# A change to a kernel

A Trainium2 kernel in Tile for eight cores. Each change is traced through the code before it is run; then its result is given, and at the end why.

## The inputs

From the reference program:

~~~python
D_MODEL = 2048
BATCH = 1
SEQ = 256
DEPTH = 1
CTX_LEN = 256
GRID_W = 64
MLA_HEADS = 8
MLA_Q_RANK = 512
MLA_KV_RANK = 512
MLA_NOPE = 128
MLA_ROPE = 64
MLA_V = 128
MLA_QK = MLA_NOPE + MLA_ROPE
ROPE_BASE = 10000.0
Q_BLOCK = 128
DN_HEADS = 8
DN_DK = 128
DN_DV = 128
DN_CONV = 3
DN_CHUNK = 64
FFN_HIDDEN = 5504
FFN_CONV = 3
EPS = 1e-6
IN_SPLITS = (MLA_Q_RANK, MLA_KV_RANK, MLA_ROPE,
             DN_HEADS * DN_DK, DN_HEADS * DN_DK, DN_HEADS * DN_DV, DN_HEADS * DN_DV,
             2 * DN_HEADS, 2 * DN_HEADS, D_MODEL, D_MODEL)
IN_WIDTH = sum(IN_SPLITS)
kernel_name = 'hybrid_mla_gdn_convglu_dit'
_drawn_inputs = setup_float32
def setup_float32(seed: int = 0) -> dict:
    key = jax.random.key(0)
    ks = jax.random.split(key, 32)
    L, D, H = DEPTH, D_MODEL, DN_HEADS
    f32 = jnp.float32
    def nrm(i, shape, scale):
        return jax.random.normal(ks[i], shape, f32) * scale
    def gain(i, n):
        return 1.0 + 0.01 * jax.random.normal(ks[i], (L, n), f32)
    dt = jnp.exp(jax.random.uniform(ks[20], (L, 2, H), f32, math.log(1e-3), math.log(1e-1)))
    dt_bias = dt + jnp.log(-jnp.expm1(-dt))
    a_log = jnp.log(jax.random.uniform(ks[21], (L, 2, H), f32, 1.0, 16.0))
    return {
        'x': nrm(0, (BATCH, SEQ, D), 1.0),
        'c': nrm(1, (BATCH, D), 1.0),
        'ctx': nrm(2, (BATCH, CTX_LEN, D), 1.0),
        'c_ctx': nrm(3, (D,), 1.0),
        'w_ada': nrm(4, (L, D, 6 * D), 0.5 * D ** -0.5),
        'b_ada': nrm(5, (L, 6 * D), 0.01),
        'norm_mix': gain(6, D),
        'w_in': nrm(7, (L, D, IN_WIDTH), D ** -0.5),
        'q_a_norm': gain(8, MLA_Q_RANK),
        'w_q_b': nrm(9, (L, MLA_Q_RANK, MLA_HEADS * MLA_QK), MLA_Q_RANK ** -0.5),
        'kv_a_norm': gain(10, MLA_KV_RANK),
        'w_kv_b': nrm(11, (L, MLA_KV_RANK, MLA_HEADS * (MLA_NOPE + MLA_V)), MLA_KV_RANK ** -0.5),
        'q_norm': gain(12, MLA_QK),
        'k_norm': gain(13, MLA_QK),
        'w_o_mla': nrm(14, (L, MLA_HEADS * MLA_V, D), (MLA_HEADS * MLA_V) ** -0.5),
        'dn_conv': nrm(15, (L, DN_CONV, DN_HEADS * (2 * DN_DK + DN_DV)), DN_CONV ** -0.5),
        'dn_a_log': a_log,
        'dn_dt_bias': dt_bias,
        'dn_o_norm': gain(16, DN_DV),
        'w_o_dn': nrm(17, (L, DN_HEADS * DN_DV, D), (DN_HEADS * DN_DV) ** -0.5),
        'w_out': nrm(18, (L, D, D), D ** -0.5),
        'norm_ffn': gain(19, D),
        'w_ffn_up': nrm(22, (L, D, 2 * FFN_HIDDEN), D ** -0.5),
        'ffn_conv': nrm(23, (L, FFN_CONV, FFN_HIDDEN), FFN_CONV ** -0.5),
        'w_ffn_down': nrm(24, (L, FFN_HIDDEN, D), FFN_HIDDEN ** -0.5),
    }
def setup_float32(seed=0):
    import zlib
    import numpy as np
    out = dict(_drawn_inputs(seed))
    spreads = {}
    factors = {'ctx': 3.594,
     'b_ada': 5.844,
     'norm_mix': 8.0,
     'q_a_norm': 29.332,
     'w_q_b': 4.249,
     'kv_a_norm': 30.094,
     'q_norm': 24.539,
     'k_norm': 28.008,
     'dn_a_log': 2.811,
     'dn_o_norm': 33.951,
     'norm_ffn': 37.729}
    for name, (base, spread) in spreads.items():
        noise = np.random.default_rng([zlib.crc32(name.encode()), seed]).standard_normal(out[name].shape)
        drawn = base * np.exp(spread * noise) if base else spread * noise
        out[name] = jnp.asarray(drawn.astype(out[name].dtype))
    for name, factor in factors.items():
        out[name] = (out[name] * factor).astype(out[name].dtype)
    return out
def setup_inputs():
    return {k: jnp.asarray(v).astype(jnp.bfloat16) for k, v in setup_float32(0).items()}
~~~

## The kernel

This version passes the check below. Parts that the changes do not touch are left out, as marked.

~~~python
import numpy as np
from contextlib import ExitStack
from concourse import mybir, bass
F32 = mybir.dt.float32
F16 = mybir.dt.float16
BF = mybir.dt.bfloat16
I32 = mybir.dt.int32
AF = mybir.ActivationFunctionType
OP = mybir.AluOpType
AX = mybir.AxisListType
# ... lines 11 to 23 stand in the diff
def input_shard_spec():
    return {}
def _masks():
    p = np.arange(128)[:, None]
    f = np.arange(128)[None, :]
    q, g = p % 64, np.arange(64)[None, :]
    same = (p // 64) == (f // 64)
    m = {}
    m["ident"] = p == f
# ... lines 33 to 50 left out
def _rope():
    out = np.zeros((128, 2, 2, 64), np.float32)
    inv = 10000.0 ** (-np.arange(16, dtype=np.float32) / 16)
    for t in range(2):
        tok = t * 128 + np.arange(128)
        for half, pos in ((0, tok // 64), (1, tok % 64)):
            ang = pos[:, None].astype(np.float32) * inv[None, :]
# ... lines 58 to 63 left out
def kernel(tc, ins, outs):
    with ExitStack() as es:
        es.enter_context(tc.manual_schedule(engines={mybir.EngineType.SP}))
        _body(tc, ins, outs, es)
def _body(tc, ins, outs, es):
    nc = tc.nc
    V, A, P, G = nc.vector, nc.scalar, nc.tensor, nc.gpsimd
    big = es.enter_context(tc.sbuf_pool(name="big", bufs=1))
    pp = es.enter_context(tc.psum_pool(name="ps", bufs=8))
    def ps(shape, dt=F32):
        t = pp.tile([128, 512], F32, name="ps", tag="ps")
        n = int(np.prod(shape[1:]))
        if dt == F32:
            v = t[:, 0:n]
        else:
            v = t[:].bitcast(dt)[:, 0:n]
        if len(shape) == 3:
            v = v.rearrange("p (a b) -> p a b", a=shape[1])
        elif len(shape) == 4:
            v = v.rearrange("p (a b c) -> p a b c", a=shape[1], b=shape[2])
        return v
# ... lines 85 to 87 left out
    free = [(0, ARENA)]
    live = []
# ... lines 90 to 99 left out
    def alloc(n, end):
        n = (n + 31) // 32 * 32
        small = n <= KB or end >= 90
        for i in (range(len(free) - 1, -1, -1) if small else range(len(free))):
            o, m = free[i]
            if m >= n:
# ... lines 106 to 112 left out
                live.append((end, off, n))
                return off
        raise RuntimeError(f"arena full at stage {stage[0]} for {n}: free {free}, live {sorted(live, key=lambda x: -x[2])[:40]}")
    def enter(n):
        stage[0] = n
        for e in [x for x in live if x[0] < n]:
            live.remove(e)
            release(e[1], e[2])
        for k in [k for k in rot if rot[k][2] < n]:
            del rot[k]
    def T(shape, dt, name=None, tag=None, bufs=1, end=None):
        cnt[0] += 1
        n = int(np.prod(shape[1:])) * (4 if dt in (F32, I32) else 2)
        if end is None:
            end = stage[0] if name is None else ENDS.get(name, 99)
        assert end >= stage[0], (name, end, stage[0])
        if tag is not None:
            if tag not in rot:
                rot[tag] = [[alloc(n, end) for _ in range(bufs)], 0, end]
            offs, i, _ = rot[tag]
            rot[tag][1] = i + 1
            off = offs[i % len(offs)]
        else:
            off = alloc(n, end)
        return big.tile(shape, dt, name=name or f"t{cnt[0]}", offset=off)
    def ag(out, in_, pattern="R p f -> S p R f"):
        with tc.collective(replica_groups=GROUP, shared_outs=[out], sems=1) as cc:
            (r,) = cc.sems
            inc = cc.remote_dma_broadcast_einops(out, in_, remote_sem=r, repeat=pattern)
            cc.wait_inc(r, inc, acquire=[out])
    A.preload_act_table_set("exp_and_others")
    pid = nc.sync.partition_id()
# ... lines 145 to 149 left out
    ddec = nc.inline_tensor(_decay_masks(), name="cdec")
    drope = nc.inline_tensor(_rope(), name="crope")
    crow = T([32, 128], BF, "crow")
    A.dma_start(out=crow[0:16, :], in_=ins["c_ctx"].rearrange("(k p) -> k p", p=128))
    A.dma_start(out=crow[16:32, :], in_=ins["c"][0].rearrange("(k p) -> k p", p=128))
    ncm = sum(mk[n].shape[1] for n in names)
    cm = T([128, ncm], F16, "cm")
    A.dma_start(out=cm[:, 0:128], in_=dmask[:, 0:128])
# ... lines 158 to 161 left out
    vr = T([32, 128], BF, "vr")
    V.memset(vr[:], 0.0)
    A.dma_start(out=vr[0:2, :], in_=ins["norm_mix"][0].rearrange("(k p) -> k p", p=128)[bass.ds(pida * 2, 2), :])
    bada = ins["b_ada"][0].rearrange("(s k p) -> s k p", s=6, p=128)
    for t in range(2):
        A.dma_start(out=vr[2 + 6 * t:8 + 6 * t, :], in_=bada[:, bass.ds(pida * 2 + t, 1), :].rearrange("s k p -> (s k) p"))
    A.dma_start(out=vr[14:16, :], in_=ins["norm_ffn"][0].rearrange("(k p) -> k p", p=128)[bass.ds(pida * 2, 2), :])
    vb = T([128, 544], BF, "vb")
    A.dma_start(out=vb[:, 512:528], in_=ins["dn_a_log"][0].rearrange("d h -> (d h)").partition_broadcast(128))
    A.dma_start(out=vb[:, 528:544], in_=ins["dn_dt_bias"][0].rearrange("d h -> (d h)").partition_broadcast(128))
    vr2 = T([32, 128], BF, "vr2")
    vr3 = T([32, 128], BF, "vr3")
    G.memset(vr3[:], 0.0)
# ... lines 175 to 181 stand in the diff
    xsrc = [ins["ctx"][0][0:128, :], ins["ctx"][0][128:256, :], ins["x"][0][0:128, :], ins["x"][0][128:256, :]]
    for t in range(4):
        SP.dma_start(out=xin[t][:], in_=xsrc[t])
    for kh in range(2):
        for s in range(2):
            SP.dma_start(out=wada1[:, kh * 8:kh * 8 + 8, s, :], in_=wav[:, kh * 8:kh * 8 + 8, s, bass.ds(pid * 256, 256)])
    SP.dma_start(out=cm[:, 128:], in_=dmask[:, 128:])
    idH = M["ident"]
    idF_ = T([128, 128], F32, "idF_")
# ... lines 191 to 193 left out
    for n in ("negLmF", "negLmB", "blk", "sel0", "sel1", "LcF", "LcB"):
        t_ = T([128, M[n].shape[1]], F32, n if n in ENDS else "f" + n)
        G.tensor_copy(t_[:], M[n])
        MF[n] = t_[:]
    idB = T([128, 128], BF, "idB")
    V.tensor_copy(idB[:], idH)
    mh = T([128, 16], F32, "mh")
    G.memset(mh[:], -0.5)
    ones = T([128, 128], F32, "ones")
    G.memset(ones[:], 1.0)
    onesb = T([128, 1], BF, "onesb")
    G.memset(onesb[:], 1.0)
    def rsq(out, in_):
        n = in_.shape[-1]
        G.tensor_tensor(out=out, in0=in_, in1=mh[:, 0:n], op=OP.pow)
    ct32 = T([32, 128], F32, "ct32")
    A.activation(ct32[:], crow[:], AF.Tanh, scale=0.5)
    V.tensor_scalar(out=ct32[:], in0=ct32[:], scalar1=0.5, scalar2=0.5, op0=OP.mult, op1=OP.add)
    csil = T([32, 128], F16, "csil")
    V.tensor_tensor(out=csil[:], in0=ct32[:], in1=crow[:], op=OP.mult)
    pct = ps([128, 32], F16)
    P.transpose(pct, csil[:], M["ident"][0:32, 0:32])
    cT = T([128, 32], F16, "cT")
    V.tensor_copy(cT[:], pct)
    pvt = ps([128, 32], BF)
    P.transpose(pvt, vr[:], idB[0:32, 0:32])
    vT = T([128, 32], F32, "vT")
    V.tensor_copy(vT[:], pvt)
    b1 = T([128, 2], F32, "b1")
    V.tensor_scalar(out=b1[:], in0=vT[:, 3:15:6], scalar1=1.0, scalar2=None, op0=OP.add)
    sst = T([128, 4], F32, "sst")
# ... lines 225 to 232 stand in the diff
        V.tensor_scalar(out=sst[:, t:t + 1], in0=sst[:, t:t + 1], scalar1=1.0 / 2048, scalar2=EPS, op0=OP.mult, op1=OP.add)
        rsq(rx[:, t:t + 1], sst[:, t:t + 1])
        V.tensor_scalar(out=xh[:], in0=xin[t][:], scalar1=rx[:, t:t + 1], scalar2=None, op0=OP.mult)
        for b in range(2):
            pt = ps([128, 8, 128], F16)
            for k in range(8):
                P.transpose(pt[:, k, :], xh[:, (b * 8 + k) * 128:(b * 8 + k + 1) * 128], idH)
            dst = xT[:, b * 8:b * 8 + 8, t * 128:(t + 1) * 128]
            if b == 0:
                V.tensor_copy(dst, pt)
            else:
                A.copy(dst, pt)
    enter(1)
    pads = [[ps([128, 2]) for t in range(2)] for s in range(2)]
    cTv = cT[:].rearrange("p (w k) -> p w k", w=2)
    for kh in range(2):
        for s in range(2):
            for t in range(2):
                for k in range(kh * 8, kh * 8 + 8):
                    P.matmul(pads[s][t], lhsT=wada1[:, k, s, t * 128:(t + 1) * 128], rhs=cTv[:, :, k], start=(k == 0), stop=(k == 15))
    pay1 = T([128, 2, 2, 2], F32, "pay1")
    for t in range(2):
        V.tensor_scalar(out=pay1[:, 0, t, :], in0=pads[1][t], scalar1=b1[:, t:t + 1], scalar2=vT[:, t:t + 1], op0=OP.add, op1=OP.mult)
        V.tensor_scalar(out=pay1[:, 1, t, :], in0=pads[0][t], scalar1=vT[:, 2 + 6 * t:3 + 6 * t], scalar2=None, op0=OP.add)
    ev1 = T([128, 8, 8], F32, "ev1")
    win = ins["w_in"][0].rearrange("(k p) n -> p k n", p=128)
    wdk = T([128, 16, 128], BF, "wdk")
    wtk = T([128, 16, 96], BF, "wtk")
    wlt = T([128, 16, 128], BF, "wlt")
    wdv = T([128, 16, 128], BF, "wdv")
    wdq = T([128, 16, 128], BF, "wdq")
    wz = T([128, 16, 128], BF, "wz")
    wga = T([128, 16, 2, 256], BF, "wga")
    G.tensor_copy(wdk[0:1, :, 0:1], pay1[0:1, 0, 0, 0:1].unsqueeze(1).to_broadcast([1, 16, 1]))
    def ld_win(w_, c0, n, src):
        for kq in range(4):
            SP.dma_start(out=w_[:, kq * 4:kq * 4 + 4, c0:c0 + n], in_=win[:, kq * 4:kq * 4 + 4, bass.ds(src, n)])
    oQ, oK, oV, oZ = 1088, 2112, 3136, 4160
    oDA, oGA, oGB = 5184, 5216, 7264
    ld_win(wdk, 0, 128, pid * 128 + oK)
    SP.dma_start(out=vr2[0:4, :], in_=ins["q_a_norm"][0].rearrange("(k p) -> k p", p=128))
    SP.dma_start(out=vr2[4:8, :], in_=ins["kv_a_norm"][0].rearrange("(k p) -> k p", p=128))
    SP.dma_start(out=vr2[8:17, :], in_=ins["dn_conv"][0].rearrange("t (j r p) -> (t j) r p", j=3, p=128)[:, bass.ds(pid, 1), :].rearrange("a r p -> (a r) p"))
    ld_win(wtk, 64, 32, oDA)
    ld_win(wtk, 0, 64, 1024)
    ld_win(wlt, 0, 128, pid * 128)
    cdec = T([128, 4, 64], BF, "cdec")
    SP.dma_start(out=cdec[:], in_=ddec[:, :].rearrange("p (a b) -> p a b", a=4))
    ld_win(wdv, 0, 128, pid * 128 + oV)
    ld_win(wdq, 0, 128, pid * 128 + oQ)
    wq = T([128, 4, 192], BF, "wq")
    wkv = T([128, 4, 256], BF, "wkv")
    SP.dma_start(out=wkv[:], in_=ins["w_kv_b"][0].rearrange("(r p) n -> p r n", p=128)[:, :, bass.ds(pid * 256, 256)])
    SP.dma_start(out=wq[:], in_=ins["w_q_b"][0].rearrange("(r p) n -> p r n", p=128)[:, :, bass.ds(pid * 192, 192)])
    rope = T([128, 2, 2, 64], F32, "rope")
    SP.dma_start(out=rope[:], in_=drope[:, :].rearrange("p (t a b) -> p t a b", t=2, a=2))
    SP.dma_start(out=vb[:, 0:192], in_=ins["q_norm"][0].partition_broadcast(128))
    SP.dma_start(out=vb[:, 192:384], in_=ins["k_norm"][0].partition_broadcast(128))
    SP.dma_start(out=vb[:, 384:512], in_=ins["dn_o_norm"][0].partition_broadcast(128))
    ld_win(wz, 0, 128, pid * 128 + oZ)
    for i in range(2):
        for kq in range(4):
            SP.dma_start(out=wga[:, kq * 4:kq * 4 + 4, i, :], in_=win[:, kq * 4:kq * 4 + 4, bass.ds(pid * 256 + (oGA, oGB)[i], 256)])
    xs = T([128, 2, 256], BF, "xs")
    SP.dma_start(out=xs[:], in_=ins["x"][0].rearrange("(t p) n -> p t n", p=128)[:, :, bass.ds(pid * 256, 256)])
    for j in range(6):
        n = 128 if j < 5 else 48
        SP.dma_start(out=vr3[3 * j:3 + 3 * j, 0:n], in_=ins["ffn_conv"][0][:, bass.ds(pid * 688 + j * 128, n)])
    wom = T([128, 8, 256], BF, "wom")
# ... lines 302 to 315 stand in the diff
                A.activation(o, i, AF.Identity, scale=s1, bias=s2)
            elif q == 6:
                G.tensor_scalar(out=o, in0=i, scalar1=s1, scalar2=s2, op0=OP.mult, op1=OP.add)
            else:
# ... lines 320 to 330 stand in the diff
    V.tensor_scalar(out=vF[:, 8:17], in0=pv2[:, 8:17], scalar1=0.5, scalar2=None, op0=OP.mult)
    V.tensor_copy(vF[:, 0:8], pv2[:, 0:8])
    lsc = T([128, 1], F32, "lsc")
    V.tensor_copy(lsc[:], vF[:, bass.ds(pidv, 1)])
    padk = T([128, 2, 258], F16, "padk")
    padv = T([128, 2, 258], F16, "padv")
    padq = T([128, 1, 258], F16, "padq")
    for t_ in (padk, padv, padq):
        V.memset(t_[:, :, 0:1], 0.0)
        V.memset(t_[:, :, 257:258], 0.0)
    cdg = T([128, 9, 128], F16, "cdg")
    for q in (1, 2, 0):
        for j in range(3):
            G.tensor_scalar(out=cdg[:, 3 * q + j, :], in0=idH, scalar1=vF[:, 8 + 3 * j + q:9 + 3 * j + q], scalar2=None, op0=OP.mult)
    def conv_silu(padt, n, q, out):
# ... lines 346 to 362 stand in the diff
    kt = T([128, 512], F16, "kt")
    vt = T([128, 512], F16, "vt")
    qt = T([128, 256], F16, "qt")
    krf = T([128, 4, 64], F32, "krf")
    dadb = T([128, 4, 32], F32, "dadb")
    zt = T([128, 2, 128], F32, "zt")
    evl = T([128, 8, 512], F16, "evl")
    evs = T([128, 8, 4], F32, "evs")
    bS = T([128, 2, 4], F32, "bS")
# ... lines 372 to 382 left out
    VK = T([128, 2, 4, 2, 128], F16, "VK")
    KE = T([128, 2, 4, 128], F16, "KE")
    ide = T([128, 2, 4, 2, 128], F16, "ide")
    nrm = T([128, 8], F32, "nrm")
    rn = T([128, 8], F32, "rn")
    eg = T([128, 8], F32, "eg")
    beg = T([128, 8], F32, "beg")
    een = T([128, 8], F32, "een")
# ... lines 391 to 399 stand in the diff
        p = ps([128, 4])
        for t in range(4):
            P.matmul(p[:, t:t + 1], lhsT=lsq[:, t * 128:(t + 1) * 128], rhs=onesb[:], start=True, stop=True)
        lss = T([128, 4], F32, "lss")
        V.tensor_copy(lss[:], p)
        with tc.collective(replica_groups=GROUP, shared_outs=[evl[:], evs[:]], sems=1) as cc:
            (r,) = cc.sems
            inc = cc.remote_dma_broadcast_einops(evl[:], latp[:], remote_sem=r, repeat="R p f -> S p R f")
            inc += cc.remote_dma_broadcast_einops(evs[:], lss[:], remote_sem=r, repeat="R p f -> S p R f")
            cc.wait_inc(r, inc, acquire=[evl[:], evs[:]])
        yield
    def z_done(p, t):
        A.copy(zt[:, t, :], p)
# ... lines 413 to 419 stand in the diff
    def gates():
        for i in range(2):
# ... lines 422 to 428 stand in the diff
                            V.tensor_scalar(out=tg[:, i], in0=tg[:, i], scalar1=0.5, scalar2=0.5, op0=OP.mult, op1=OP.add)
                        yield
    mod = T([128, 3, 2], F32, "mod")
    g2b = T([128, 256], F32, "g2b")
    wa2 = {}
    def ada2(s_, i):
        w = wa2[s_]
        if s_ < 5:
            p = ps([128, 2])
            for ct in range(2):
                for k in range(16):
                    P.matmul(p[:, ct:ct + 1], lhsT=w[:, k, ct * 128:(ct + 1) * 128], rhs=cT[:, 16 + k:17 + k], start=(k == 0), stop=(k == 15))
                if ct == 0:
                    yield
            V.tensor_tensor(out=mod[:, i, :], in0=p, in1=vT[:, 2 + s_:14 + s_:6], op=OP.add)
            if s_ == 4:
                V.scalar_tensor_tensor(out=mod[:, 2, :], in0=mod[:, 2, :], scalar=1.0, in1=vT[:, 14:16], op0=OP.add, op1=OP.mult)
        else:
            p = ps([128, 256])
            for k in range(16):
                P.matmul(p, lhsT=cT[:, 16 + k:17 + k].to_broadcast([128, 128]), rhs=w[:, k, :], start=(k == 0), stop=(k == 15))
                if k == 7:
                    yield
            V.tensor_tensor(out=g2b[:], in0=p, in1=bg2[:], op=OP.add)
        yield
    def chain(*gs):
        for g in gs:
            yield from g
    def mat(tag="nm", bufs=14):
        return T([128, 4, 64], F16, tag=tag, bufs=bufs, end=4)[:]
    def mm8(l, r):
        p = ps(B4)
        for t in range(4):
            for h in H:
                P.matmul(p[h, t, :], lhsT=l[h, t, :], rhs=r[h, t, :], start=True, stop=True)
        return p
    def tr8(x):
        p = ps(B4, F16)
        for t in range(4):
            for h in H:
                P.transpose(p[h, t, :], x[h, t, :], M["id64"][h, :])
        return p
    def evac(p, e, add=None):
        o = mat()
        if add is not None:
            V.tensor_tensor(out=o, in0=p, in1=add, op=OP.add)
        elif e == 0:
            A.copy(o, p)
# ... lines 477 to 479 left out
    st = [dict(), dict()]
    def sq_norm(src, n, c0):
# ... lines 482 to 485 left out
    def dn_k():
        conv_silu(padk, 2, 1, kt[:].rearrange("p (a b) -> p a b", a=2))
        ksq = T([128, 512], BF, "ksq")
        A.activation(ksq[:], kt[:], AF.Square)
        yield
        p = ps([128, 4, 128], F16)
        for t in range(4):
            P.transpose(p[:, t, :], kt[:, t * 128:(t + 1) * 128], idH)
        pn = sq_norm(ksq, 4, 0)
        V.tensor_scalar(out=nrm[:, 0:4], in0=pn, scalar1=EPS, scalar2=None, op0=OP.add)
        rsq(rn[:, 0:4], nrm[:, 0:4])
        V.tensor_tensor(out=Kt[:], in0=p, in1=bc(rn[:, 0:4], [128, 4, 128]), op=OP.mult)
# ... lines 498 to 501 left out
        A.copy(KT[:], p)
        yield
    def dn_gate():
        dsel = T([128, 4, 4], F32, "dsel")
        V.tensor_copy(dsel[:].rearrange("p x t -> p t x").unsqueeze(3), dadb[:].rearrange("p t (x h) -> p t x h", h=8)[:, :, :, bass.ds(pidv, 1)])
        dta = T([128, 2, 4], F32, "dta")
        V.tensor_tensor(out=dta[:], in0=dsel[:, 0:2, :], in1=asel[:, 2:4].unsqueeze(2).to_broadcast([128, 2, 4]), op=OP.add)
        dn_ = T([128, 2, 4], F32, "dn_")
        V.scalar_tensor_tensor(out=dn_[:], in0=dta[:], scalar=-1.0, in1=dta[:], op0=OP.mult, op1=OP.min)
        A.activation(dn_[:], dn_[:], AF.Exp)
        A.activation(dn_[:], dn_[:], AF.Ln, bias=1.0)
        V.scalar_tensor_tensor(out=gS[:], in0=dta[:], scalar=0.0, in1=dn_[:], op0=OP.max, op1=OP.add)
        V.scalar_tensor_tensor(out=gS[:], in0=gS[:], scalar=-1.0, in1=nea[:].unsqueeze(2).to_broadcast([128, 2, 4]), op0=OP.mult, op1=OP.mult)
        ab = T([128, 2, 4], F32, "ab")
        V.scalar_tensor_tensor(out=ab[:], in0=dsel[:, 2:4, :], scalar=-1.0, in1=dsel[:, 2:4, :], op0=OP.mult, op1=OP.min)
        A.activation(ab[:], ab[:], AF.Exp)
        num = T([128, 2, 4], F32, "num")
        V.tensor_scalar(out=num[:], in0=dsel[:, 2:4, :], scalar1=0.0, scalar2=None, op0=OP.is_ge)
        V.tensor_tensor(out=bS[:], in0=ab[:], in1=num[:], op=OP.max)
        V.tensor_scalar(out=ab[:], in0=ab[:], scalar1=1.0, scalar2=None, op0=OP.add)
        V.reciprocal(ab[:], ab[:])
        V.tensor_tensor(out=bS[:], in0=bS[:], in1=ab[:], op=OP.mult)
        V.tensor_scalar(out=nb[:], in0=bS[:], scalar1=-1.0, scalar2=None, op0=OP.mult)
        yield
    def decay(d, lat):
        n = 2 if lat else 4
        p = ps([128, n, 64])
        g = gS[:, d, 4 - n:4]
        P.matmul(p, lhsT=idB[:], rhs=cdec[:, (2 if lat else 0) + d, :].unsqueeze(1).to_broadcast([128, n, 64]), start=True, stop=False)
# ... lines 531 to 534 left out
        P.matmul(p, lhsT=MF["negLmF" if d == 0 else "negLmB"], rhs=bc(g, [128, n, 64]), start=False, stop=True)
# ... lines 536 to 563 left out
        V.tensor_tensor(out=een[:], in0=gc[:, 1, :], in1=gc[:, 0, :], op=OP.add)
        A.activation(een[:], een[:], AF.Exp)
        V.tensor_tensor(out=beg[:], in0=eg[:], in1=nb[:].rearrange("p d t -> p (d t)"), op=OP.mult)
# ... lines 567 to 615 left out
    def dn_vq():
# ... lines 617 to 619 left out
        qsq = T([128, 256], BF, "qsq")
# ... lines 621 to 633 left out
        V.tensor_scalar(out=nrm[:, 4:6], in0=pn, scalar1=128.0, scalar2=128.0 * EPS, op0=OP.mult, op1=OP.add)
# ... lines 635 to 637 left out
        V.tensor_tensor(out=Qt[:], in0=pq, in1=bc(rn[:, 4:6], [128, 2, 128]), op=OP.mult)
# ... lines 639 to 659 left out
    def dn_scan():
# ... lines 661 to 675 left out
        for th in range(2):
# ... lines 677 to 703 left out
        S = [None, None]
        for i in range(7):
            for d in range(2):
# ... lines 707 to 713 left out
                s_ = T([128, 128], F16, tag=f"S{d}", bufs=7, end=4)
# ... lines 715 to 737 left out
        V.tensor_scalar(out=oss[:], in0=oss[:], scalar1=1.0 / 128, scalar2=EPS, op0=OP.mult, op1=OP.add)
# ... lines 739 to 748 left out
    def z_gate():
        thz = T([128, 2, 128], F32, "thz")
        A.activation(thz[:], zt[:], AF.Tanh, scale=0.5)
        V.scalar_tensor_tensor(out=zt[:], in0=thz[:], scalar=1.0, in1=zt[:], op0=OP.add, op1=OP.mult)
        V.scalar_tensor_tensor(out=zt[:], in0=zt[:], scalar=0.5, in1=vb[:, 384:512].unsqueeze(1).to_broadcast([128, 2, 128]), op0=OP.mult, op1=OP.mult)
        yield
    def mla():
        lsum = T([128, 2, 4], F32, "lsum")
        V.tensor_reduce(out=lsum[:], in_=evs[:].rearrange("p (x r) t -> p x t r", x=2), axis=AX.X, op=OP.add)
        V.tensor_scalar(out=lsum[:], in0=lsum[:], scalar1=1.0 / 512, scalar2=EPS, op0=OP.mult, op1=OP.add)
# ... lines 759 to 767 left out
        for t in range(4):
            p = ps([128, 256])
            for r in range(4):
                P.matmul(p, lhsT=evl[:, 4 + r, t * 128:(t + 1) * 128], rhs=wkv[:, r, :], start=(r == 0), stop=(r == 3))
            A.activation(mjk[:, 0:64], krf[:, t, :], AF.Square, accum_out=sk[:, t:t + 1])
            A.activation(mjk[:, 0:128], p[:, 0:128], AF.Square, accum_out=su[:, t:t + 1])
            V.tensor_copy(kvs[:, t, :], p)
            if t >= 2:
                p = ps([128, 192])
                for r in range(4):
                    P.matmul(p, lhsT=evl[:, r, t * 128:(t + 1) * 128], rhs=wq[:, r, :], start=(r == 0), stop=(r == 3))
                A.activation(mjk[:], p, AF.Square, accum_out=sq_[:, t - 2:t - 1])
# ... lines 780 to 784 left out
        V.tensor_tensor(out=arg[:, 0:4], in0=arg[:, 0:4], in1=su[:], op=OP.mult)
        V.tensor_tensor(out=arg[:, 0:4], in0=arg[:, 0:4], in1=sk[:], op=OP.add)
        V.tensor_tensor(out=arg[:, 4:6], in0=arg[:, 4:6], in1=sq_[:], op=OP.add)
        V.tensor_scalar(out=arg[:, 0:4], in0=arg[:, 0:4], scalar1=1.0 / 192, scalar2=EPS, op0=OP.mult, op1=OP.add)
        V.tensor_scalar(out=arg[:, 4:6], in0=arg[:, 4:6], scalar1=1.0 / 192, scalar2=None, op0=OP.mult)
# ... lines 790 to 792 left out
        for t in range(4):
            A.activation(vv[:, t, :], kvs[:, t, 128:256], AF.Copy, scale=skv[:, t:t + 1])
        yield
        skr = T([128, 4], F32, "skr")
        V.tensor_tensor(out=skr[:], in0=skv[:], in1=rr[:, 0:4], op=OP.mult)
# ... lines 798 to 801 left out
        def do_rope(dst, src):
            m1 = T([128, 2, 64], F32, tag="rp1", bufs=2, end=4)
            m2 = T([128, 2, 64], F32, tag="rp2", bufs=2, end=4)
            V.tensor_tensor(out=m1[:], in0=src, in1=rope[:, :, 0, :], op=OP.mult)
            for a in range(2):
                V.tensor_tensor(out=m2[:].rearrange("p t (h a f) -> p t h a f", h=2, a=2)[:, :, :, a, :],
                                in0=src.rearrange("p t (h a f) -> p t h a f", h=2, a=2)[:, :, :, 1 - a, :],
                                in1=rope[:, :, 1, :].rearrange("p t (h a f) -> p t h a f", h=2, a=2)[:, :, :, a, :], op=OP.mult)
            V.tensor_tensor(out=dst, in0=m1[:], in1=m2[:], op=OP.add)
        for t in range(2, 4):
            V.scalar_tensor_tensor(out=kr_[:, t - 2, :], in0=krf[:, t, :], scalar=rr[:, t:t + 1], in1=vb[:, 320:384], op0=OP.mult, op1=OP.mult)
            V.scalar_tensor_tensor(out=qr_[:, t - 2, :], in0=qs[:, t - 2, 128:192], scalar=rr[:, 2 + t:3 + t], in1=vb[:, 128:192], op0=OP.mult, op1=OP.mult)
        yield
        for t in range(4):
            V.scalar_tensor_tensor(out=kn[:, t, 0:128], in0=kvs[:, t, 0:128], scalar=skr[:, t:t + 1], in1=vb[:, 192:320], op0=OP.mult, op1=OP.mult)
        for t in range(2):
            V.scalar_tensor_tensor(out=kn[:, t, 128:192], in0=krf[:, t, :], scalar=rr[:, t:t + 1], in1=vb[:, 320:384], op0=OP.mult, op1=OP.mult)
# ... lines 819 to 821 left out
        for t in range(2):
            V.scalar_tensor_tensor(out=qn[:, t, 0:128], in0=qs[:, t, 0:128], scalar=rr[:, 4 + t:5 + t], in1=vb[:, 0:128], op0=OP.mult, op1=OP.mult)
# ... lines 824 to 830 left out
        A.copy(kTn[:], p.rearrange("p a b -> p (a b)"))
# ... lines 832 to 840 left out
        A.copy(qTn[:], p[:, 0].rearrange("p a b -> p (a b)"))
        V.tensor_copy(qTr[:], p[0:64, 1].rearrange("p a b -> p (a b)"))
        yield
        SC = 192.0 ** -0.5
        PT = T([128, 4, 2, 128], BF, "PT")
        prs, sms = [], []
        for t in range(2):
            p = ps([128, 512])
            P.matmul(p, lhsT=qTn[:, t * 128:(t + 1) * 128], rhs=kTn[:], start=True, stop=False)
            P.matmul(p, lhsT=qTr[:, t * 128:(t + 1) * 128], rhs=kTr[:], start=False, stop=True)
# ... lines 851 to 857 stand in the diff
            sms.append(sm)
            yield
        for t in range(2):
            V.reciprocal(sms[t][:], sms[t][:])
            prb = T([128, 512], BF, tag="prb", bufs=2, end=4)
            V.tensor_scalar(out=prb[:], in0=prs[t][:], scalar1=sms[t][:], scalar2=None, op0=OP.mult)
            pt = ps([128, 4, 128], BF)
            for j in range(4):
                P.transpose(pt[:, j, :], prb[:, j * 128:(j + 1) * 128], idB[:])
            if t == 0:
                V.tensor_copy(PT[:, :, t, :], pt)
            else:
                A.copy(PT[:, :, t, :], pt)
# ... lines 871 to 874 left out
        A.copy(ymT[:], pym)
        ag(evm[:], ymT[:])
        yield
    mm0 = T([128, 2, 256], F32, "mm0")
    evm = T([128, 8, 256], BF, "evm")
    evd = T([128, 8, 256], BF, "evd")
    ymT = T([128, 256], BF, "ymT")
    ydT = T([128, 256], BF, "ydT")
    def merge_mla():
        for ct in range(2):
            pm = ps([128, 256])
            for r in range(8):
                P.matmul(pm, lhsT=wom[:, r, ct * 128:(ct + 1) * 128], rhs=evm[:, r, :], start=(r == 0), stop=(r == 7))
            V.tensor_tensor(out=mm0[:, ct, :], in0=tg[:, 0, ct, :], in1=pm, op=OP.mult)
            yield
    def run(g, n=99):
        for _ in range(n):
# ... lines 892 to 908 stand in the diff
    A.activation(nea[:], asel[:, 0:2], AF.Exp)
    K = dn_k()
    run(tokp(wtk, 96, 0, tok_done(0)))
    run(K, 1)
    run(tokp(wtk, 96, 1, tok_done(1)))
    run(K, 1)
    run(tokp(wtk, 96, 2, tok_done(2)))
    run(tokp(wtk, 96, 3, tok_done(3)))
# ... lines 917 to 928 stand in the diff
    run(lat_send())
    run(sysm, 1)
    run(dv, 1)
    run(dn_cum())
    run(inv, 1)
    run(dv, 1)
    run(inv, 1)
    run(dv, 1)
    run(inv, 1)
    run(dv, 1)
    run(inv, 1)
    A.preload_act_table_set("exp_and_others")
    run(vq, 1)
# ... lines 942 to 1011 stand in the diff
    for ct in range(2):
        pm = ps([128, 256])
        for r in range(8):
            P.matmul(pm, lhsT=wod[:, r, ct * 128:(ct + 1) * 128], rhs=evd[:, r, :], start=(r == 0), stop=(r == 7))
        m1 = T([128, 256], F32, tag="mg", bufs=2)
        V.tensor_tensor(out=m1[:], in0=tg[:, 1, ct, :], in1=pm, op=OP.mult)
        mrg = T([128, 256], BF, f"mrg{ct}")
        V.tensor_tensor(out=mrg[:], in0=m1[:], in1=mm0[:, ct, :], op=OP.add)
# ... lines 1020 to 1025 stand in the diff
        for t in range(2):
            P.transpose(pxs[:, ct, t, :], xs[:, t, ct * 128:(ct + 1) * 128], idB[:])
    xsT = T([128, 2, 256], F32, "xsT")
    V.tensor_copy(xsT[:], pxs.rearrange("p a t b -> p a (t b)"))
    x1T = T([128, 2, 256], F32, "x1T")
    pay6 = [T([128, 262], BF, f"pay6{ct}") for ct in range(2)]
    sq6 = T([128, 2, 256], BF, "sq6")
    ev6 = []
    pw = [ps([128, 256]) for _ in range(2)]
    for b in range(2):
        for ct in range(2):
            for r in range(8):
                P.matmul(pw[ct], lhsT=wot[:, r * 2 + b, ct * 128:(ct + 1) * 128], rhs=ev5[b][:, r, :], start=(b == 0 and r == 0), stop=(b == 1 and r == 7))
    ps6 = ps([128, 2, 2])
    for ct in range(2):
        V.scalar_tensor_tensor(out=x1T[:, ct, :], in0=pw[ct], scalar=mod[:, 0, ct:ct + 1], in1=xsT[:, ct, :], op0=OP.mult, op1=OP.add)
        A.activation(sq6[:, ct, :], x1T[:, ct, :], AF.Square)
        V.tensor_scalar(out=pay6[ct][:, 0:256], in0=x1T[:, ct, :], scalar1=mod[:, 2, ct:ct + 1], scalar2=None, op0=OP.mult)
        V.tensor_copy(pay6[ct][:, 256:257], mod[:, 1, ct:ct + 1])
        V.tensor_copy(pay6[ct][:, 257:258], mod[:, 1, ct:ct + 1])
        for t in range(2):
            P.matmul(ps6[:, ct, t:t + 1], lhsT=sq6[:, ct, t * 128:(t + 1) * 128], rhs=onesb[:], start=True, stop=True)
        V.tensor_copy(pay6[ct][:, 258:260], ps6[:, ct, :])
        V.tensor_tensor(out=pay6[ct][:, 260:262], in0=ps6[:, ct, :], in1=pay6[ct][:, 258:260], op=OP.subtract)
        e = T([128, 8, 262], BF, f"ev6{ct}")
        ag(e[:], pay6[ct][:])
        ev6.append(e)
    px1 = ps([128, 2, 2, 128])
    for t in range(2):
        for ct in range(2):
            P.transpose(px1[:, t, ct, :], x1T[:, ct, t * 128:(t + 1) * 128], idF)
    x1t = T([128, 2, 256], F32, "x1t")
    V.tensor_copy(x1t[:], px1.rearrange("p t c b -> p t (c b)"))
    ss2 = T([128, 2], F32, "ss2")
    ss4 = T([128, 2, 4], F32, "ss4")
    for ct in range(2):
        V.tensor_reduce(out=ss4[:, ct, :], in_=ev6[ct][:, :, 258:262].rearrange("p r c -> p c r"), axis=AX.X, op=OP.add)
    V.tensor_reduce(out=ss2[:], in_=ss4[:].rearrange("p c (h t) -> p t c h", h=2), axis=AX.XY, op=OP.add)
    V.tensor_scalar(out=ss2[:], in0=ss2[:], scalar1=1.0 / 2048, scalar2=EPS, op0=OP.mult, op1=OP.add)
# ... lines 1065 to 1069 left out
        V.tensor_scalar(out=r2b[:, t, :], in0=ones[:], scalar1=r2[:, t:t + 1], scalar2=None, op0=OP.mult)
# ... lines 1071 to 1073 left out
    wdv_ = ins["w_ffn_down"][0].rearrange("(r q) n -> q r n", r=8)
    G.tensor_copy(wdn[0:1, :, :, 0:1], ev6[0][0:1, 0, 0:48].rearrange("p (j r) -> p j r", j=6).unsqueeze(3))
    for j in range(6):
        n = 128 if j < 5 else 48
        for rh in range(2):
            SP.dma_start(out=wdn[0:n, j, rh * 4:rh * 4 + 4], in_=wdv_[j * 128:j * 128 + n, rh * 4:rh * 4 + 4, bass.ds(pid * 256, 256)])
    acts = []
    for j in range(6):
        n = 128 if j < 5 else 48
        pgv = [ps([128, 257]) for _ in range(2)]
        steps = [(b, s_) for b in range(2) for s_ in range(2)] if j == 0 else [(b, s_) for s_ in range(2) for b in range(2)]
        for b, s_ in steps:
            for r in range(8):
                P.matmul(pgv[s_][0:n], lhsT=wup[:, r * 2 + b, s_ * 688 + j * 128:s_ * 688 + j * 128 + n], rhs=ev6[b][:, r, 0:257],
                         start=(b == 0 and r == 0), stop=(b == 1 and r == 7))
        pg_, pv_ = pgv
        bb = T([128, 2], F32, tag="bb", bufs=3)
        V.tensor_copy(bb[0:n, 0:1], pg_[0:n, 256:257])
        V.tensor_copy(bb[0:n, 1:2], pv_[0:n, 256:257])
        gp = T([128, 258], F32, tag="gp", bufs=2)
        G.memset(gp[:, 0:1], 0.0)
        G.memset(gp[:, 257:258], 0.0)
        gtmp = T([128, 256], F32, tag="gtmp", bufs=2)
        V.tensor_tensor(out=gtmp[0:n], in0=pg_[0:n, 0:256], in1=rbc[0:n], op=OP.mult)
        A.activation(gp[0:n, 1:257], gtmp[0:n], AF.Identity, bias=bb[0:n, 0:1])
        u = T([128, 256], F32, tag="fu", bufs=2)
        wc = 3 * j
        V.tensor_scalar(out=u[0:n], in0=gp[0:n, 0:256], scalar1=vG[0:n, wc:wc + 1], scalar2=None, op0=OP.mult)
        for q in (1, 2):
            V.scalar_tensor_tensor(out=u[0:n], in0=gp[0:n, q:q + 256], scalar=vG[0:n, wc + q:wc + q + 1], in1=u[0:n], op0=OP.mult, op1=OP.add)
        th = T([128, 256], F32, tag="fth", bufs=2)
        A.activation(th[0:n], u[0:n], AF.Tanh)
        V.scalar_tensor_tensor(out=u[0:n], in0=th[0:n], scalar=1.0, in1=u[0:n], op0=OP.add, op1=OP.mult)
        vl = T([128, 256], F32, tag="fvl", bufs=2)
        V.tensor_tensor(out=vl[0:n], in0=pv_[0:n, 0:256], in1=rbc[0:n], op=OP.mult)
        act = T([128, 256], BF, tag="act", bufs=2)
        V.scalar_tensor_tensor(out=act[0:n], in0=vl[0:n], scalar=bb[0:n, 1:2], in1=u[0:n], op0=OP.add, op1=OP.mult)
        e7 = T([128, 8, 256], BF, f"e7_{j}")
# ... lines 1112 to 1129 stand in the diff
~~~

## The check

Each version is built for the chip and then run in the instruction-level simulator with its race detector on. The run must end, and the outputs must be finite and agree with the reference within bounds. A version can fail by a data race, a semaphore race, a deadlock, NaN or inf, wrong values, a read of memory that it has not written, or a refusal by the build. The simulator fills memory that was never written with NaN and refuses most reads of bytes that still belong to an earlier tile. Tile gives a tile its slot at its first write; tiles of one tag take their slots in the order in which the code first writes them, while other ready work may be reordered; a deadlock over slots is found when the kernel is built.

## Change 1, to the kernel above

~~~diff
--- before.py
+++ after.py
@@ -11,13 +11,15 @@
 GROUP = [list(range(8))]
 EPS = 1e-6
 KB = 1024
-ENDS = dict(crow=0, vr=0, vr2=2, vr3=6, wada1=1, wdk=2, wdv=2, wtk=2, wlt=2, wdq=2, wz=2, wga=3, wq=4, wkv=4, rope=4, vb=4, xs=8, wom=5, wod=7,
-            wot=8, ct32=0, csil=0, cT=6, xT=1, sst=0, rx=0, pay1=1, ev1=1, hT=3, padk=2, padv=2, padq=2, wup=9, wdn=10, cdec=3,
+ENDS = dict(crow=0, vr=0, vr2=2, vr3=7, wada1=1, wdk=2, wdv=2, wtk=2, wlt=2, wdq=2, wz=2, wga=3, wq=4, wkv=4, rope=4, vb=4, xs=8, wom=5, wod=7,
+            wot=8, ct32=0, csil=0, cT=7, xT=1, sst=0, rx=0, pay1=1, ev1=1, hTc=2, hTl=3, padk=2, padv=2, padq=2, wup=9, wdn=10, cdec=3,
             mrg0=7, mrg1=7, ev50=8, ev51=8, xsT=8, x1T=9, pay60=9, pay61=9, sq6=8, ev60=9, ev61=9, r2b=9, rbc=9,
-            bg2=6, tg=7, mm0=7, evd=7)
+            bg2=7, tg=7, mm0=7, evd=7)
 for _n in ("kt qt vt dadb krf zt latp lsq lss evl evs D DT ksq qsq Kt KT Vt Qt QT AT VK KE UW ATr QM thz ojk ydt mjk kvs qs kn qn vv kTn kTr "
            "qTn qTr PT ymT ydT ide Qe kr_ qr_ cdg negLmF negLmB fblk fsel0 fsel1 LcF LcB evm").split():
     ENDS[_n] = 4
+for _n in "latp lsq ksq kt vt qt qsq cdg lss".split():
+    ENDS[_n] = 2
 for _t in range(4):
     ENDS[f"xin{_t}"] = 0
     ENDS[f"xh{_t}"] = 0
@@ -175,7 +177,7 @@
     G.memset(vr2[:], 0.0)
     SP = nc.sync
     xin = [T([128, 2048], BF, f"xin{t}") for t in range(4)]
-    xhs = [T([128, 2048], F16, f"xh{t}") for t in range(2)]
+    xhs = [T([128, 2048], F16, f"xh{t}") for t in range(4)]
     xT = T([128, 16, 512], F16, "xT")
     wada1 = T([128, 16, 2, 256], BF, "wada1")
     wav = ins["w_ada"][0].rearrange("(k p) (s c) -> p k s c", p=128, s=6)
@@ -225,8 +227,8 @@
     rx = T([128, 4], F32, "rx")
     junk = T([128, 2048], BF)
     for t in range(4):
-        xh = xhs[t % 2]
-        if t % 2 == 0:
+        xh = xhs[t]
+        if t != 1:
             A.activation(junk[:], xin[t][:], AF.Square, accum_out=sst[:, t:t + 1])
         else:
             V.scalar_tensor_tensor(out=xh[:], in0=xin[t][:], scalar=1.0, in1=xin[t][:], op0=OP.mult, op1=OP.mult, accum_out=sst[:, t:t + 1])
@@ -302,14 +304,17 @@
     wod = T([128, 8, 256], BF, "wod")
     SP.dma_start(out=wom[:], in_=ins["w_o_mla"][0].rearrange("(r p) n -> p r n", p=128)[:, :, bass.ds(pid * 256, 256)])
     SP.dma_start(out=wod[:], in_=ins["w_o_dn"][0].rearrange("(r p) n -> p r n", p=128)[:, :, bass.ds(pid * 256, 256)])
-    wot = T([128, 16, 256], BF, "wot")
-    SP.dma_start(out=wot[:], in_=ins["w_out"][0].rearrange("(k p) n -> p k n", p=128)[:, :, bass.ds(pid * 256, 256)])
     ag(ev1[:], pay1[:].rearrange("p a b c -> p (a b c)"))
     ev1v = ev1[:].rearrange("p r (a t w) -> p r a t w", a=2, t=2)
-    hT = T([128, 16, 512], F16, "hT")
+    hTc = T([128, 16, 256], F16, "hTc")
+    hTl = T([128, 16, 256], F16, "hTl")
+    ET = mybir.EngineType
+    region = ExitStack()
+    region.enter_context(tc.manual_schedule(engines={ET.PE, ET.Activation, ET.DVE, ET.Pool}))
+    hh = (hTc, hTl)
     for k in range(16):
         for w in range(2):
-            o, i = hT[:, k, w * 256:w * 256 + 256], xT[:, k, w * 256:w * 256 + 256]
+            o, i = hh[w][:, k, :], xT[:, k, w * 256:w * 256 + 256]
             s1, s2 = ev1v[:, k // 2, 0, k % 2, w:w + 1], ev1v[:, k // 2, 1, k % 2, w:w + 1]
             q = (2 * k + w) % 8
             if q in (1, 4):
@@ -320,11 +325,10 @@
                 V.tensor_scalar(out=o, in0=i, scalar1=s1, scalar2=s2, op0=OP.mult, op1=OP.add)
     enter(2)
     wup = T([128, 16, 1376], BF, "wup")
-    ET = mybir.EngineType
-    region = ExitStack()
-    region.enter_context(tc.manual_schedule(engines={ET.PE, ET.Activation, ET.DVE, ET.Pool}))
     B4 = [128, 4, 64]
     H = (slice(0, 64), slice(64, 128))
+    def hs(k, t):
+        return hh[t // 2][:, k, (t % 2) * 128:(t % 2) * 128 + 128]
     pv2 = ps([128, 32], BF)
     P.transpose(pv2, vr2[:], idB[0:32, 0:32])
     vF = T([128, 32], F32, "vF")
@@ -346,17 +350,20 @@
         p = ps([128, n, 256])
         for j in range(3):
             P.matmul(p, lhsT=cdg[:, 3 * q + j, :], rhs=padt[:, :, j:j + 256], start=(j == 0), stop=(j == 2))
-        th = T([128, 2, 256], F16, tag="cth", bufs=2, end=4)
+        th = T([128, 2, 256], F16, tag="cth", bufs=2, end=2)
         th = th[:, 0:n, :]
         A.activation(th, p, AF.Tanh)
         V.scalar_tensor_tensor(out=out, in0=th, scalar=1.0, in1=p, op0=OP.add, op1=OP.mult)
-    def proj(w, n0, n1, kstep, done):
-        p = ps([128, n1 - n0])
+    def proj(w, full, kstep, done):
+        pl = ps([128, 256])
+        pc = ps([128, 256]) if full else None
         for k in range(16):
-            P.matmul(p, lhsT=w[:, k, :], rhs=hT[:, k, n0:n1], start=(k == 0), stop=(k == 15))
+            if full:
+                P.matmul(pc, lhsT=w[:, k, :], rhs=hTc[:, k, :], start=(k == 0), stop=(k == 15))
+            P.matmul(pl, lhsT=w[:, k, :], rhs=hTl[:, k, :], start=(k == 0), stop=(k == 15))
             if k % kstep == kstep - 1:
                 if k == 15:
-                    done(p)
+                    done([pc, pl] if full else [pl])
                 yield
     def bc(ap, shape):
         return ap.unsqueeze(2).to_broadcast(shape)
@@ -391,9 +398,11 @@
     ech = T([128, 2, 8], F32, "ech")
     def lat_done(p):
         latp = T([128, 512], F16, "latp")
-        A.activation(latp[:], p, AF.Copy, scale=lsc[:, 0:1])
         lsq = T([128, 512], BF, "lsq")
-        A.activation(lsq[:], p, AF.Square)
+        for w in range(2):
+            A.activation(latp[:, w * 256:w * 256 + 256], p[w], AF.Copy, scale=lsc[:, 0:1])
+        for w in range(2):
+            A.activation(lsq[:, w * 256:w * 256 + 256], p[w], AF.Square)
         lat_done.t = (latp, lsq)
     def lat_send():
         latp, lsq = lat_done.t
@@ -413,7 +422,7 @@
     def tokp(w, n, t, done):
         p = ps([128, n])
         for k in range(16):
-            P.matmul(p, lhsT=hT[:, k, t * 128:(t + 1) * 128], rhs=w[:, k, 0:n], start=(k == 0), stop=(k == 15))
+            P.matmul(p, lhsT=hs(k, t), rhs=w[:, k, 0:n], start=(k == 0), stop=(k == 15))
         done(p)
         yield
     tg = T([128, 2, 2, 256], F16, "tg")
@@ -422,7 +431,7 @@
             p = ps([128, 2, 256])
             for ct in range(2):
                 for k in range(16):
-                    P.matmul(p[:, ct, :], lhsT=wga[:, k, i, ct * 128:(ct + 1) * 128], rhs=hT[:, k, 256:512], start=(k == 0), stop=(k == 15))
+                    P.matmul(p[:, ct, :], lhsT=wga[:, k, i, ct * 128:(ct + 1) * 128], rhs=hTl[:, k, :], start=(k == 0), stop=(k == 15))
                     if k % 8 == 7:
                         if k == 15 and ct == 1:
                             A.activation(tg[:, i], p, AF.Tanh, scale=0.5)
@@ -851,7 +860,7 @@
             mx = T([128, 1], F32, tag="mx", bufs=2, end=4)
             V.reduce_max(out=mx[:], in_=p, axis=AX.X)
             V.tensor_scalar(out=mx[:], in0=mx[:], scalar1=-SC, scalar2=None, op0=OP.mult)
-            pr_ = T([128, 512], F32, tag="pr_", bufs=2, end=4)
+            pr_ = T([128, 512], F16, tag="pr_", bufs=2, end=4)
             sm = T([128, 1], F32, tag="sm", bufs=2, end=4)
             A.activation(pr_[:], p, AF.Exp, scale=SC, bias=mx[:], accum_out=sm[:])
             prs.append(pr_)
@@ -892,17 +901,19 @@
             if next(g, 0) == 0:
                 return
     def k_done(p):
-        A.copy(padk[:, :, 1:257], p.rearrange("p (a b) -> p a b", a=2))
+        A.copy(padk[:, 0, 1:257], p[0])
+        V.tensor_copy(padk[:, 1, 1:257], p[1])
     def v_done(p):
-        A.copy(padv[:, :, 1:257], p.rearrange("p (a b) -> p a b", a=2))
+        A.copy(padv[:, 0, 1:257], p[0])
+        V.tensor_copy(padv[:, 1, 1:257], p[1])
     def q_done(p):
-        A.copy(padq[:, :, 1:257], p.rearrange("p (a b) -> p a b", a=1))
+        A.copy(padq[:, 0, 1:257], p[0])
     def tok_done(t):
         def f(p):
             A.copy(dadb[:, t, :], p[:, 64:96])
             A.copy(krf[:, t, :], p[:, 0:64])
         return f
-    run(proj(wdk, 0, 512, 4, k_done))
+    run(proj(wdk, True, 4, k_done))
     asel = T([128, 4], F32, "asel")
     V.tensor_copy(asel[:].unsqueeze(2), vb[:, 512:544].rearrange("p (x h) -> p x h", h=8)[:, :, bass.ds(pidv, 1)])
     nea = T([128, 2], F32, "nea")
@@ -917,12 +928,20 @@
     run(K, 1)
     A.preload_act_table_set("natural_log_exp_and_others")
     run(dn_gate())
-    lat = proj(wlt, 0, 512, 4, lat_done)
-    dv = proj(wdv, 0, 512, 4, v_done)
-    dq = proj(wdq, 256, 512, 8, q_done)
+    lat = proj(wlt, True, 4, lat_done)
+    dv = proj(wdv, True, 4, v_done)
+    dq = proj(wdq, False, 8, q_done)
     zz = chain(tokp(wz, 128, 2, lambda p: z_done(p, 0)), tokp(wz, 128, 3, lambda p: z_done(p, 1)))
     gt = gates()
     inv, vq, scan, m, mg = dn_inv(), dn_vq(), dn_scan(), mla(), merge_mla()
+    def load_wa2(s_, gate=None):
+        w = T([128, 16, 256], BF, tag="wa2", bufs=2, end=7)
+        if gate is not None:
+            G.tensor_copy(w[0:1, 0, 0:1], gate)
+        for kq in range(4):
+            SP.dma_start(out=w[:, kq * 4:kq * 4 + 4, :], in_=wav[:, kq * 4:kq * 4 + 4, s_, bass.ds(pid * 256, 256)])
+        wa2[s_] = w
+    a2 = chain(ada2(2, 0), ada2(3, 1))
     run(lat, 4)
     sysm = dn_sys()
     run(sysm, 1)
@@ -942,70 +961,62 @@
     run(dq, 1)
     run(inv, 2)
     run(dq, 1)
+    run(m, 1)
+    run(inv, 2)
     run(vq, 1)
-    run(inv, 1)
+    run(m, 1)
+    run(inv, 2)
     run(vq, 1)
-    run(inv, 1)
+    run(m, 1)
+    run(inv, 2)
     run(vq, 1)
-    run(zz)
+    run(m, 1)
+    run(zz, 1)
+    run(inv, 2)
+    run(vq, 1)
+    run(m, 1)
+    run(zz, 1)
+    run(z_gate())
     enter(3)
-    G.tensor_copy(wup[0:1, 0, 0:1], evl[0:1, 0, 0:1])
+    load_wa2(2, evl[0:1, 0, 0:1])
+    load_wa2(3)
     wuv = ins["w_ffn_up"][0].rearrange("(k p) (s n) -> p k s n", p=128, s=2)
     for k in range(16):
         for s_ in range(2):
             SP.dma_start(out=wup[:, k:k + 1, s_ * 688:(s_ + 1) * 688], in_=wuv[:, k:k + 1, s_, bass.ds(pid * 688, 688)])
-    run(z_gate())
+    run(inv, 2)
+    run(vq, 1)
+    run(m, 1)
     run(gt, 1)
     run(inv, 2)
+    run(m, 1)
     run(vq, 1)
-    run(gt, 1)
-    run(inv, 2)
-    run(vq, 1)
-    run(gt, 1)
-    run(m, 1)
-    run(inv, 2)
-    run(vq, 1)
-    run(gt, 1)
-    run(m, 1)
-    run(inv, 2)
-    run(gt, 2)
-    run(m, 1)
-    run(inv, 2)
-    run(gt, 2)
-    enter(4)
-    def load_wa2(s_):
-        w = T([128, 16, 256], BF, tag="wa2", bufs=2, end=6)
-        for kq in range(4):
-            SP.dma_start(out=w[:, kq * 4:kq * 4 + 4, :], in_=wav[:, kq * 4:kq * 4 + 4, s_, bass.ds(pid * 256, 256)])
-        wa2[s_] = w
-    load_wa2(2)
-    load_wa2(3)
-    run(m, 1)
     run(scan, 1)
     run(m, 1)
     run(scan, 1)
+    run(gt, 1)
     run(m, 1)
     run(scan, 2)
+    run(a2, 1)
     for i in range(7):
-        run(m, 2 if i in (1, 3) else 1)
+        run(m, 1)
         run(scan, 1)
+        run(gt, 1)
+        run(a2, 1)
     run(m)
     run(scan, 1)
-    enter(5)
-    run(mg)
-    run(ada2(2, 0))
-    run(ada2(3, 1))
-    region.close()
+    run(gt)
+    run(a2)
     load_wa2(4)
     load_wa2(5)
     bg2 = T([128, 256], BF, "bg2")
     SP.dma_start(out=bg2[:], in_=ins["b_ada"][0][bass.ds(pid * 256 + 5 * 2048, 256)].partition_broadcast(128))
-    run(ada2(4, 2))
-    run(ada2(5, 3))
-    pv3 = ps([128, 32], BF)
-    P.transpose(pv3, vr3[:], idB[0:32, 0:32])
-    vG = T([128, 32], F32, "vG")
-    V.tensor_scalar(out=vG[:], in0=pv3, scalar1=0.5, scalar2=None, op0=OP.mult)
+    enter(4)
+    wot = T([128, 16, 256], BF, "wot")
+    SP.dma_start(out=wot[:], in_=ins["w_out"][0].rearrange("(k p) n -> p k n", p=128)[:, :, bass.ds(pid * 256, 256)])
+    enter(5)
+    run(mg)
+    region.close()
     enter(7)
     wdn = T([128, 6, 8, 256], BF, "wdn")
     ev5 = []
@@ -1020,6 +1031,12 @@
         e = T([128, 8, 256], BF, f"ev5{ct}")
         ag(e[:], mrg[:])
         ev5.append(e)
+    run(ada2(4, 2))
+    run(ada2(5, 3))
+    pv3 = ps([128, 32], BF)
+    P.transpose(pv3, vr3[:], idB[0:32, 0:32])
+    vG = T([128, 32], F32, "vG")
+    V.tensor_scalar(out=vG[:], in0=pv3, scalar1=0.5, scalar2=None, op0=OP.mult)
     enter(8)
     pxs = ps([128, 2, 2, 128], BF)
     for ct in range(2):
@@ -1112,18 +1129,19 @@
         ag(e7[0:n], act[0:n])
         acts.append(e7)
     enter(10)
-    for t in range(2):
-        p = ps([128, 256])
+    for t, c0, c1 in ((0, 0, 256), (1, 0, 128), (1, 128, 256)):
+        w_ = c1 - c0
+        p = ps([128, w_])
         first = True
         for j in range(6):
             n = 128 if j < 5 else 48
             for r in range(8):
-                P.matmul(p, lhsT=acts[j][0:n, r, t * 128:(t + 1) * 128], rhs=wdn[0:n, j, r, :], start=first, stop=(j == 5 and r == 7))
+                P.matmul(p, lhsT=acts[j][0:n, r, t * 128:(t + 1) * 128], rhs=wdn[0:n, j, r, c0:c1], start=first, stop=(j == 5 and r == 7))
                 first = False
         fo = T([128, 256], F32, tag="fo", bufs=2)
-        V.tensor_tensor(out=fo[:], in0=p, in1=g2b[:], op=OP.mult)
+        V.tensor_tensor(out=fo[:, 0:w_], in0=p, in1=g2b[:, c0:c1], op=OP.mult)
         fb = T([128, 256], BF, tag="fb", bufs=2)
-        V.tensor_tensor(out=fb[:], in0=fo[:], in1=x1t[:, t, :], op=OP.add)
-        e8 = T([128, 8, 256], BF, f"e8_{t}")
-        ag(e8[:], fb[:])
-        SP.dma_start(out=outs[0][0, t * 128:(t + 1) * 128, :], in_=e8[:].rearrange("p r c -> p (r c)"))
+        V.tensor_tensor(out=fb[:, 0:w_], in0=fo[:, 0:w_], in1=x1t[:, t, c0:c1], op=OP.add)
+        e8 = T([128, 8, w_], BF, f"e8_{t}_{c0}")
+        ag(e8[:], fb[:, 0:w_])
+        SP.dma_start(out=outs[0][0, t * 128:(t + 1) * 128, :].rearrange("p (r c) -> p r c", r=8)[:, :, c0:c1], in_=e8[:])
~~~

### Trace

**Step 1. Hunks in order.**
- ENDS: vr3, cT and bg2 go to 7. hT becomes hTc=2 and hTl=3. latp, lsq, ksq, kt, vt, qt, qsq, cdg and lss drop from 4 to 2.
- Stage 0: four xh tiles; three of the four sums of squares run on ScalarE through `junk`.
- Stage 1: the wot load leaves; hTc and hTl are made; the manual region for four engines opens before the modulation.
- proj: two PSUM tiles; consumers (lat_done, k_done, v_done, q_done) take a list; tokp uses `hs`; gates uses hTl.
- cth end=2; `pr_` becomes F16.
- Schedule: m, inv, vq, zz, gt, scan and a2 are interleaved anew; wa2 loads (tag wa2, bufs=2, end=7) move to stage 3; wot to stage 4; `ada2(4,2)`, `ada2(5,3)` and vG to stage 7.
- Output: three pieces (t=0 full, t=1 in two halves), with e8 and fb widths following.

**Step 2. Stage 0.** Can an xh be overwritten while still being read? With `xh = xhs[t]`, each t owns its tile, so no sharing remains. The loop over `range(4)` in the ENDS block already sets `xh0` to `xh3` to 0. `junk` is written by t=0, 2, 3 on one engine and never read. sst columns 0, 2, 3 come from ScalarE and column 1 from VectorE, each before its own `tensor_scalar`. All four columns are written.

**Step 3. Modulation.** `o, i = hh[w][:, k, :], xT[:, k, w * 256:w * 256 + 256]`: w=0 is context (xsrc 0 and 1), w=1 is x. For k=0, k=7 and k=15 both halves get 256 columns, so all 16x256 of each tile is written. Readers: `hs(k, t)` gives hTc for t=0,1 and hTl for t=2,3, with offsets 0 and 128. gates previously read columns 256:512, which is hTl. The indices agree.

**Step 4. proj.** Do the two sums share a bank? Each `ps` call makes a full [128,512] F32 tile, one 2 KiB bank. pc and pl therefore have separate banks, and `start=(k == 0)` of one cannot clear the other's bits; the Trainium skill's PSUM page limits that clearing to the bank written.

With full=True, `done([pc, pl])` passes context first; lat_done writes `w * 256` from `p[w]`, filling 0:512 of latp and lsq. k_done and v_done write rows 0 and 1 of padk and padv. q_done takes `p[0]`, which is pl alone since full=False. pc is None there and is not touched. VectorE reads one PSUM operand and writes F16 into SBUF, which is legal.

pl is made before pc but pc is written first. Slots follow first writes, so this leaves no inversion.

**Step 5. PSUM slots.** Can eight banks run out? lat finishes in `run(lat, 4)`. dv holds two across yields, beside inv. Later dq holds one. In the last interleave gt holds one and a2 one, beside whatever m and scan hold over a yield. In m's printed parts each `p` is evacuated in the run that makes it. The inv and scan bodies are left out, so their held banks cannot be counted. In the printed lines nothing reaches eight.

**Step 6. Generator counts.** inv after the unchanged `run(inv, 2)`: before, 1+1+2x5=12; now 2x4 before enter(3) and 2x2 after, 12. vq: before 3+3, now 4+2. scan: 1, 1, 2, 7, 1 in both. zz has two yields and is run twice, so both halves of zt exist before `run(z_gate())`. gt has 8 yields; it gets 1+1+7 and then a drain, all at stage 3. a2 has four yields; it gets 1+7 and a drain. m is drained before `enter(4)`.

**Step 7. Tiles that now end at 2.** Which are touched after enter(3)? hTc is read by the k, lat and dv projections and tokp 0 and 1, all earlier. wz is read by zz, now earlier. latp, lsq and lss are read in lat_send, earlier. ksq and kt appear in dn_k, completed at stage 2. cdg and cth serve conv_silu.

vt, qt and qsq live in dn_vq, whose lines 617–619, 621–633 and 639–659 are partly left out. Five of its seven runs now precede enter(3), where four did before. padv and padq already ended at 2, so the convolutions fit within the earlier four. Whether the reads of qt, vt and qsq all fall within five runs is not visible. The printed order (qsq at 620, the nrm and Qt lines at 634 and 637, then 21 more lines) puts those reads ahead of a long remainder. This stays open.

**Step 8. evm and others across enter.** evm ends at 4 but `run(mg)` follows `enter(5)`. At enter(5) it is released, yet no T call stands between that and the merge reads: mg makes only PSUM tiles and mm0 already exists. wot is allocated at stage 4, while evm is live. wdn comes after the reads. wom=5 holds. So the bytes are intact.

**Step 9. wa2, SP and ada2.** `a2` is created before the loads, but `w = wa2[s_]` runs at the first next, after `load_wa2(2)` and `load_wa2(3)`. The gate copies evl (F16, one element) to w; evl was acquired in lat_send. The first DMA covers that element, so it is ordered behind the Pool write.

wup lost its own gate, but SP keeps code order.

`load_wa2(4)` reuses slot 0 after ada2(2) has been traced to its end; `load_wa2(5)` reuses slot 1 after ada2(3). Each SP wait refers to earlier code, so no cycle forms from these. `ada2(4,2)` at stage 7 reads wa2, cT and bg2, all ending at 7; vr3 ends at 7 too. mod[:, 2] is used at stage 8, after it; g2b at stage 10.

**Step 10. m earlier.** m now begins at stage 2 and reads evs, evl, wkv, wq, krf, vb and rope. lat_send precedes it; the SP loads were issued in stage 1 and are tracked. krf's four token blocks were written by the tok_done calls. `pr_` in F16 holds exponentials of at most 1; the sum is in F32 `sm`; `prb` takes an F16 input with a F32 scalar. Legal and accurate enough.

**Step 11. Output.** Pieces (0,0,256), (1,0,128), (1,128,256). rhs `wdn[0:n, j, r, c0:c1]`, g2b and x1t use the same columns. `e8` is [128,8,w_] and the output view takes `[:, :, c0:c1]` from r blocks of 256: column r*256+c, matching each core's slice. The three pieces cover 256 and 256 columns per core.

fb has two slots, so the third piece rewrites the first's bytes, which the first broadcast reads. The write comes after that read in code and on a tile address Tile sees, and Tile's semaphores track such a write after a read.

**Step 12. Space.** hT's 16 KiB is unchanged in sum. Two more xh tiles add 8 KiB at stage 0, and wot's 8 KiB leaves the early stages. wa2's 16 KiB moves earlier, into stage 3, where nine tiles have gone. ARENA is not printed, so no total can be formed.

**Step 13. Weighing.** No fault was met in the printed lines. The riskiest access is evm read after `enter(5)`, closed by `run(mg)` standing directly below with no allocation between. The remaining doubt is qt, vt and qsq in the unprinted part of dn_vq, and then the PSUM count. The forecast is a pass.

Verdict before the run: it passes the check (chance of passing: 77 in 100).

### Result

The version passed the check.

## Why change 1 passed

A near version deadlocked:

~~~text
concourse.bass_interp.DeadlockException: Deadlock detected!
Tile hTc_436 (needed by I-444, InstTensorScalarPtr from kernel.py::327) is waiting for a slot of tag 'offset=32320 bytes=8192 bufs=1 align_bytes=32' of pool 'big' (bufs=1); live tiles on the bytes of that tag's free slots: xT_135.
Tile hTl_437 (needed by I-439, InstActivation from kernel.py::325) is waiting for a slot of tag 'offset=40512 bytes=8192 bufs=1 align_bytes=32' of pool 'big' (bufs=1); live tiles on the bytes of that tag's free slots: xT_135.
If tiles on the same bytes must be live at the same time, give one of them other bytes, for example with offset= or a larger ring window.
[cut]
~~~

From that version to this one (the hunks that bear on the fault; 6 others are left out):

~~~diff
--- before.py
+++ after.py
@@ -307,13 +307,9 @@
     ag(ev1[:], pay1[:].rearrange("p a b c -> p (a b c)"))
     ev1v = ev1[:].rearrange("p r (a t w) -> p r a t w", a=2, t=2)
-    enter(2)
-    wup = T([128, 16, 1376], BF, "wup")
+    hTc = T([128, 16, 256], F16, "hTc")
+    hTl = T([128, 16, 256], F16, "hTl")
     ET = mybir.EngineType
     region = ExitStack()
     region.enter_context(tc.manual_schedule(engines={ET.PE, ET.Activation, ET.DVE, ET.Pool}))
-    B4 = [128, 4, 64]
-    H = (slice(0, 64), slice(64, 128))
-    hTc = T([128, 16, 256], F16, "hTc")
-    hTl = T([128, 16, 256], F16, "hTl")
     hh = (hTc, hTl)
     for k in range(16):
@@ -328,4 +324,8 @@
             else:
                 V.tensor_scalar(out=o, in0=i, scalar1=s1, scalar2=s2, op0=OP.mult, op1=OP.add)
+    enter(2)
+    wup = T([128, 16, 1376], BF, "wup")
+    B4 = [128, 4, 64]
+    H = (slice(0, 64), slice(64, 128))
     def hs(k, t):
         return hh[t // 2][:, k, (t % 2) * 128:(t % 2) * 128 + 128]
~~~

The place most easily broken is where hTc and hTl get their bytes. Each modulation instruction reads `xT[:, k, w * 256:w * 256 + 256]` and writes `hh[w][:, k, :]`, so xT must stay live until all 32 have run.

`T` places a tile by its stage. xT ends at 1, and `enter(2)` releases every live entry whose end is below 2. The near version ran `enter(2)` first, so `alloc` could hand xT's bytes to the new tiles. Its message shows this. hTc has offset 32320 and 8192 bytes. hTl has offset 40512, which is 32320 + 8192. For both, the live tile on the bytes is xT_135. Together they take 16384 bytes, exactly xT's 16 x 512 x 2.

hTl's first write (I-439) waits for xT's release, which waits for xT's last reader. Those readers are the modulation instructions themselves, so nothing can proceed. The build found this, so no program existed.

Here `hTc = T([128, 16, 256], F16, "hTc")` and its twin stand before the loop, and `enter(2)` stands after it. At stage 1 xT is still in `live`, so the arena cannot give its bytes away. The kernel before the change had the same protection: `hT` was made ahead of `enter(2)`. The rule comes from the printed `enter` and `T`, and the message confirms it.

On a chip. No chip run of this version is shown, and a pass in the simulator leaves that open.

The trace in hindsight. No printed step asked whether hTc and hTl could lie on xT's bytes, the one fault the near run shows. Step 3 checked only indices and step 12 only totals, so the pass was forecast without closing that risk.

Step 7 errs in "wz is read by zz, now earlier": `run(zz)` already stood before `enter(3)`, and wz already ended at 2. It also puts the Qt line at 637; by the left-out markers that line is 638. Step 9 errs in having `ada2(4,2)` read bg2: only the `else` branch, taken by `ada2(5,3)`, reads it. The recounts of steps 6 and 11 hold: inv 12, scan 12, vq 6, gt 8 yields, a2 4, three output pieces.

Steps 5 and 7 rested on left-out lines. The pass settles the PSUM doubt, since a deadlock over slots is found when the kernel is built: the eight PSUM slots suffice. It does not show whether the reads of qt, vt and qsq all fall within five runs. The evm claim of step 8 holds.

To carry over. When tiles come from a staged arena, check that an output made from an input tile is allocated before the stage call that frees that input, even though the reads come later in the code.
